# Reordering the per-turn work of the ScalarE and VectorE streams in the attention loop

A Trainium2 kernel in raw Bass, reviewed for correctness before it was run.

## The reference

~~~python
import math
import jax
import jax.numpy as jnp
from jax import lax
import numpy as np
D_MODEL = 2048
BATCH = 1
SEQ = 256
DEPTH = 2
DEC_BATCH = 1
DEC_SEQ = 512
PAST_LEN = 128
HEAD_DIM = 64
N_HEADS_TOTAL = D_MODEL // HEAD_DIM
H_C = N_HEADS_TOTAL // 4
H_A = (N_HEADS_TOTAL - H_C) // 2
H_B = N_HEADS_TOTAL - H_C - H_A
KV_A = H_A // 4
KV_B = H_B // 4
KV_C = H_C // 4
C_PATTERNS = ((128, 1), (512, 4), (2048, 16))
N_C_GROUPS = len(C_PATTERNS)
D_MIX = (H_A + H_B + H_C) * HEAD_DIM
BLOCK = 128
WIN_A = 128
GRID_W = 64
ROPE_THETA = 10000.0
T5_BUCKETS = 32
T5_MAX_DISTANCE = 1024
N_BIAS_HEADS = H_A + N_C_GROUPS * H_C
RMS_EPS = 1e-6
NEG_INF = -1e30
SPLIT_SIZES = (
    H_A * HEAD_DIM, KV_A * HEAD_DIM, KV_A * HEAD_DIM, H_A * HEAD_DIM,
    H_B * HEAD_DIM, KV_B * HEAD_DIM, KV_B * HEAD_DIM, H_B * HEAD_DIM,
    N_C_GROUPS * H_C * HEAD_DIM, N_C_GROUPS * KV_C * HEAD_DIM, N_C_GROUPS * KV_C * HEAD_DIM, H_C * HEAD_DIM,
)
D_IN_PROJ = sum(SPLIT_SIZES)
kernel_name = "hybrid_parallel_group_encoder"
def rms_norm(x, g):
    xf = x.astype(jnp.float32)
    xf = xf * lax.rsqrt(jnp.mean(xf * xf, axis=-1, keepdims=True) + RMS_EPS)
    return xf * g.astype(jnp.float32)
def t5_bucket(rel):
    half = T5_BUCKETS // 2
    max_exact = half // 2
    n = jnp.abs(rel)
    log_ratio = jnp.log(jnp.maximum(n, 1).astype(jnp.float32) / max_exact) / math.log(T5_MAX_DISTANCE / max_exact)
    large = jnp.minimum(max_exact + (log_ratio * (half - max_exact)).astype(jnp.int32), half - 1)
    return jnp.where(rel > 0, half, 0) + jnp.where(n < max_exact, n, large)
def rotate_axis(x, ang):
    n2 = x.shape[-1] // 2
    x1, x2 = x[..., :n2], x[..., n2:]
    c = jnp.cos(ang)[None, :, None, :]
    s = jnp.sin(ang)[None, :, None, :]
    return jnp.concatenate([x1 * c - x2 * s, x1 * s + x2 * c], axis=-1)
def axial_rope(x, ang_row, ang_col):
    half = HEAD_DIM // 2
    return jnp.concatenate([rotate_axis(x[..., :half], ang_row), rotate_axis(x[..., half:], ang_col)], axis=-1)
def window_sink_attention(q, k, v, sink, rel_bias):
    B, S = q.shape[0], q.shape[1]
    nb = S // BLOCK
    R = H_A // KV_A
    span = BLOCK + 2 * WIN_A
    qb = (q * HEAD_DIM ** -0.5).reshape(B, nb, BLOCK, KV_A, R, HEAD_DIM).transpose(1, 0, 2, 3, 4, 5)
    pad = ((0, 0), (WIN_A, WIN_A), (0, 0), (0, 0))
    kp = jnp.pad(k.astype(jnp.float32), pad)
    vp = jnp.pad(v.astype(jnp.float32), pad)
    rel = jnp.arange(span, dtype=jnp.int32)[None, :] - WIN_A - jnp.arange(BLOCK, dtype=jnp.int32)[:, None]
    band = jnp.abs(rel) <= WIN_A
    bias = rel_bias[t5_bucket(rel)][:, :, :H_A]
    bias = bias.transpose(2, 0, 1).reshape(KV_A, R, BLOCK, span).astype(jnp.float32)
    sink_l = sink.astype(jnp.float32).reshape(KV_A, R, 1)
    def one_block(args):
        qblk, start = args
        kb = lax.dynamic_slice_in_dim(kp, start, span, axis=1)
        vb = lax.dynamic_slice_in_dim(vp, start, span, axis=1)
        kpos = start - WIN_A + jnp.arange(span, dtype=jnp.int32)
        mask = band & ((kpos >= 0) & (kpos < S))[None, :]
        s = jnp.einsum('bqhrd,bkhd->bhrqk', qblk, kb) + bias
        s = jnp.where(mask, s, NEG_INF)
        m = jnp.maximum(jnp.max(s, axis=-1), sink_l)
        e = jnp.exp(s - m[..., None])
        denom = jnp.sum(e, axis=-1) + jnp.exp(sink_l - m)
        return jnp.einsum('bhrqk,bkhd->bqhrd', e / denom[..., None], vb)
    starts = jnp.arange(nb, dtype=jnp.int32) * BLOCK
    o = lax.map(one_block, (qb, starts))
    return o.transpose(1, 0, 2, 3, 4, 5).reshape(B, S, H_A * HEAD_DIM)
def global_axial_attention(q, k, v):
    B, S = q.shape[0], q.shape[1]
    nb = S // BLOCK
    R = H_B // KV_B
    qb = (q * HEAD_DIM ** -0.5).reshape(B, nb, BLOCK, KV_B, R, HEAD_DIM).transpose(1, 0, 2, 3, 4, 5)
    kf = k.astype(jnp.float32)
    vf = v.astype(jnp.float32)
    def one_block(qblk):
        s = jnp.einsum('bqhrd,bkhd->bhrqk', qblk, kf)
        p = jax.nn.softmax(s, axis=-1)
        return jnp.einsum('bhrqk,bkhd->bqhrd', p, vf)
    o = lax.map(one_block, qb)
    return o.transpose(1, 0, 2, 3, 4, 5).reshape(B, S, H_B * HEAD_DIM)
def dilated_mixture_attention(q, k, v, rel_bias):
    B, S = q.shape[0], q.shape[1]
    nb = S // BLOCK
    R = H_C // KV_C
    qb = (q * HEAD_DIM ** -0.5).reshape(B, nb, BLOCK, N_C_GROUPS, KV_C, R, HEAD_DIM).transpose(1, 0, 2, 3, 4, 5, 6)
    kf = k.astype(jnp.float32).reshape(B, S, N_C_GROUPS, KV_C, HEAD_DIM)
    vf = v.astype(jnp.float32).reshape(B, S, N_C_GROUPS, KV_C, HEAD_DIM)
    k_groups = [kf[:, :, g] for g in range(N_C_GROUPS)]
    v_groups = [vf[:, :, g] for g in range(N_C_GROUPS)]
    offsets, biases = [], []
    for g, (w, d) in enumerate(C_PATTERNS):
        radius = w // (2 * d)
        off = jnp.arange(-radius, radius + 1, dtype=jnp.int32) * d
        b = rel_bias[t5_bucket(off)][:, H_A + g * H_C: H_A + (g + 1) * H_C]
        biases.append(b.T.reshape(KV_C, R, 1, off.shape[0]).astype(jnp.float32))
        offsets.append(off)
    def one_block(args):
        qblk, start = args
        qpos = start + jnp.arange(BLOCK, dtype=jnp.int32)
        outs, lses = [], []
        for g in range(N_C_GROUPS):
            idx = qpos[:, None] + offsets[g][None, :]
            valid = (idx >= 0) & (idx < S)
            idxc = jnp.clip(idx, 0, S - 1)
            kg = k_groups[g][:, idxc]
            vg = v_groups[g][:, idxc]
            s = jnp.einsum('bqhrd,bqkhd->bhrqk', qblk[:, :, g], kg) + biases[g]
            s = jnp.where(valid[None, None, None], s, NEG_INF)
            lse = jax.nn.logsumexp(s, axis=-1)
            p = jnp.exp(s - lse[..., None])
            outs.append(jnp.einsum('bhrqk,bqkhd->bqhrd', p, vg))
            lses.append(lse)
        alpha = jax.nn.softmax(jnp.stack(lses, axis=0), axis=0).transpose(0, 1, 4, 2, 3)
        return jnp.sum(jnp.stack(outs, axis=0) * alpha[..., None], axis=0)
    starts = jnp.arange(nb, dtype=jnp.int32) * BLOCK
    o = lax.map(one_block, (qb, starts))
    return o.transpose(1, 0, 2, 3, 4, 5).reshape(B, S, H_C * HEAD_DIM)
def trunk(x, ln_g, w_in, q_norm_a, k_norm_a, sink_a, q_norm_b, k_norm_b, q_norm_c, k_norm_c, rel_bias, w_out):
    B, S = x.shape[0], x.shape[1]
    rows = S // GRID_W
    row = jnp.repeat(jnp.arange(rows, dtype=jnp.int32), GRID_W)
    col = jnp.arange(S, dtype=jnp.int32) % GRID_W
    n_freq = HEAD_DIM // 4
    inv_freq = ROPE_THETA ** (-jnp.arange(n_freq, dtype=jnp.float32) / n_freq)
    ang_row = row.astype(jnp.float32)[:, None] * inv_freq[None, :]
    ang_col = col.astype(jnp.float32)[:, None] * inv_freq[None, :]
    points = np.cumsum(SPLIT_SIZES)[:-1].tolist()
    def heads(t):
        return t.reshape(B, S, -1, HEAD_DIM)
    for l in range(DEPTH):
        h = rms_norm(x, ln_g[l]).astype(x.dtype)
        proj = jnp.einsum('bsd,de->bse', h, w_in[l])
        qa, ka, va, ga, qb, kb, vb, gb, qc, kc, vc, gc = jnp.split(proj, points, axis=-1)
        ya = window_sink_attention(rms_norm(heads(qa), q_norm_a[l]), rms_norm(heads(ka), k_norm_a[l]),
                                   heads(va), sink_a[l], rel_bias)
        yb = global_axial_attention(axial_rope(rms_norm(heads(qb), q_norm_b[l]), ang_row, ang_col),
                                    axial_rope(rms_norm(heads(kb), k_norm_b[l]), ang_row, ang_col),
                                    heads(vb))
        yc = dilated_mixture_attention(rms_norm(heads(qc), q_norm_c[l]), rms_norm(heads(kc), k_norm_c[l]),
                                       heads(vc), rel_bias)
        mix = jnp.concatenate([ya * jax.nn.silu(ga.astype(jnp.float32)),
                               yb * jax.nn.silu(gb.astype(jnp.float32)),
                               yc * jax.nn.silu(gc.astype(jnp.float32))], axis=-1).astype(x.dtype)
        x = x + jnp.einsum('bse,ed->bsd', mix, w_out[l]).astype(x.dtype)
    return x
def setup_inputs(seed: int = 0) -> dict:
    key = jax.random.key(seed)
    ks = jax.random.split(key, 13)
    f32 = jnp.float32
    return {
        "x_prompt": jax.random.normal(ks[0], (BATCH, SEQ, D_MODEL), f32),
        "x_sample": jax.random.normal(ks[1], (DEC_BATCH, DEC_SEQ, D_MODEL), f32),
        "ln_g": 1.0 + 0.05 * jax.random.normal(ks[2], (DEPTH, D_MODEL), f32),
        "w_in": jax.random.normal(ks[3], (DEPTH, D_MODEL, D_IN_PROJ), f32) * D_MODEL ** -0.5,
        "q_norm_a": 1.0 + 0.05 * jax.random.normal(ks[4], (DEPTH, HEAD_DIM), f32),
        "k_norm_a": 1.0 + 0.05 * jax.random.normal(ks[5], (DEPTH, HEAD_DIM), f32),
        "sink_a": 0.5 * jax.random.normal(ks[6], (DEPTH, H_A), f32),
        "q_norm_b": 1.0 + 0.05 * jax.random.normal(ks[7], (DEPTH, HEAD_DIM), f32),
        "k_norm_b": 1.0 + 0.05 * jax.random.normal(ks[8], (DEPTH, HEAD_DIM), f32),
        "q_norm_c": 1.0 + 0.05 * jax.random.normal(ks[9], (DEPTH, HEAD_DIM), f32),
        "k_norm_c": 1.0 + 0.05 * jax.random.normal(ks[10], (DEPTH, HEAD_DIM), f32),
        "rel_bias": 0.1 * jax.random.normal(ks[11], (T5_BUCKETS, N_BIAS_HEADS), f32),
        "w_out": jax.random.normal(ks[12], (DEPTH, D_MIX, D_MODEL), f32) * D_MIX ** -0.5,
    }
def reference(x_prompt, x_sample, ln_g, w_in, q_norm_a, k_norm_a, sink_a, q_norm_b, k_norm_b,
              q_norm_c, k_norm_c, rel_bias, w_out):
    y_prompt = trunk(x_prompt, ln_g, w_in, q_norm_a, k_norm_a, sink_a, q_norm_b, k_norm_b,
                     q_norm_c, k_norm_c, rel_bias, w_out)
    y_sample = trunk(x_sample, ln_g, w_in, q_norm_a, k_norm_a, sink_a, q_norm_b, k_norm_b,
                     q_norm_c, k_norm_c, rel_bias, w_out)
    return (y_prompt, y_sample)
_drawn_inputs = setup_inputs
def setup_inputs(seed=0):
    import zlib
    import numpy as np
    out = dict(_drawn_inputs(seed))
    spreads = {}
    factors = {'ln_g': 6.004,
     'q_norm_a': 8.0,
     'k_norm_a': 8.0,
     'sink_a': 8.0,
     'q_norm_b': 8.0,
     'k_norm_b': 8.0,
     'q_norm_c': 8.0,
     'k_norm_c': 8.0,
     'rel_bias': 8.0}
    for name, (base, spread) in spreads.items():
        noise = np.random.default_rng([zlib.crc32(name.encode()), seed]).standard_normal(out[name].shape)
        drawn = base * np.exp(spread * noise) if base else spread * noise
        out[name] = jnp.asarray(drawn.astype(out[name].dtype))
    for name, factor in factors.items():
        out[name] = (out[name] * factor).astype(out[name].dtype)
    return out
~~~

## The kernel before

This version passed the check below.

Parts that the change does not touch are left out, as marked.

~~~python
import itertools
import math
from contextlib import ExitStack
import numpy as np
import concourse.bass as bass
from concourse import mybir
F32 = mybir.dt.float32
F32R = mybir.dt.float32r
ALU = mybir.AluOpType
ACT = mybir.ActivationFunctionType
AX_X = mybir.AxisListType.X
P = 128
D = 2048
DEPTH = 2
SEQS = (256, 512)
TOKENS = sum(SEQS)
TT = TOKENS // P
SEQ_TILES = ((0, 2), (2, 6))
DH = 64
H_A, H_B, H_C = 12, 12, 8
KV_A, KV_B, KV_C = 3, 3, 2
NG_C = 3
C_PATTERNS = ((128, 1), (512, 4), (2048, 16))
WIN_A = 128
GRID_W = 64
N_FREQ = DH // 4
BUCKETS = 32
N_BIAS = H_A + NG_C * H_C
EPS = 1e-6
MASKED = 2.0 ** 100
UNIT_RUNS = (("q", "A", H_A), ("k", "A", KV_A), ("v", "A", KV_A), ("g", "A", H_A),
             ("q", "B", H_B), ("k", "B", KV_B), ("v", "B", KV_B), ("g", "B", H_B),
             ("q", "C", NG_C * H_C), ("k", "C", NG_C * KV_C), ("v", "C", NG_C * KV_C), ("g", "C", H_C))
UNITS = [(kind, mixer) for kind, mixer, n in UNIT_RUNS for _ in range(n)]
E = len(UNITS) * DH
KC = D // P
SLAB = 512
UPS = SLAB // DH
GATE_TILES = sum(kind == "g" for kind, _ in UNITS) * DH // P
NS_IN = (E - GATE_TILES * P) // SLAB
NS_OUT = D // SLAB
NS = NS_IN + NS_OUT
CHUNKS_IN = NS_IN * KC
KPC = SLAB // P
GATE_CHUNKS = KC // KPC
CHUNKS_GATE = GATE_TILES * GATE_CHUNKS
KH = KC // 2
TH = TT // 2
NH = NS_OUT // 2
PRODUCTS = (dict(a=((0, 0),), sign=0, sums=1, b=None, to=(((0, 1), 1), ((1, 1), 1))),
# ... lines 51 to 56 left out
SUMS = (((0, 0), (1, 1), 1), ((0, 1), (1, 1), -1), ((1, 0), (0, 0), -1), ((0, 0), (0, 1), 1), ((1, 0), (1, 1), 1))
N_PROD = len(PRODUCTS)
CHUNKS_OUT = N_PROD * KH * NH
CHUNKS = CHUNKS_IN + CHUNKS_GATE + CHUNKS_OUT
OUT0 = CHUNKS_IN + CHUNKS_GATE
OUT_BANKS = TH * NH
ACC_LAYER = NS_IN * TT + N_PROD * OUT_BANKS
def out_bank(p, b):
    return (p * OUT_BANKS + b) % 8
SPARE_BANK = min(set(range(8)) - {out_bank(N_PROD - 1, b) for b in range(OUT_BANKS)})
# ... lines 67 to 69 left out
ADDS = [(p, b, quadrant, sign) for p, x in enumerate(PRODUCTS) for b in range(OUT_BANKS) for quadrant, sign in x["to"]]
ADDED_BANK = {(p, b): max(i for i, x in enumerate(ADDS) if x[:2] == (p, b)) + 1 for p in range(N_PROD) for b in range(OUT_BANKS)}
def added_half(s, g):
    return max(i for i, (_, b, quadrant, _) in enumerate(ADDS) if quadrant[0] == g and quadrant_slab(quadrant, b // TH) == s) + 1
ADDED = [[added_half(s, g) for g in range(2)] for s in range(NS_OUT)]
ADD_AT = {}
for _i, (_p, _b, _, _) in enumerate(ADDS):
    ADD_AT.setdefault((_p + 1) * KH * NH - 1 + (0, 0, 0, 1, 1, 2)[_b], []).append(_i)
SUM_UNITS = KH * NH
SUM_SLOT = [18 + 7 * u for u in range(SUM_UNITS)]
SUM_OPS = [(u, i, SUM_SLOT[u] + 7 + i // 2) for u in range(SUM_UNITS) for i in range(len(SUMS))]
SUM_STORE = [x + 10 for x in SUM_SLOT]
HALF = TOKENS // 2
GAIN = {("q", "A"): 0, ("k", "A"): 1, ("q", "B"): 2, ("k", "B"): 3, ("q", "C"): 4, ("k", "C"): 5}
U_QA, U_KA, U_VA, U_GA, U_QB, U_KB, U_VB, U_GB, U_QC, U_KC, U_VC, U_GC = np.cumsum([0] + [n for _, _, n in UNIT_RUNS])[:-1].tolist()
def some(first, n):
    return list(range(first, first + n))
SLAB_UNITS = [some(U_QA, 8), some(U_QA + 8, 4) + some(U_KA, 3) + [U_KC], some(U_QB, 8), some(U_QB + 8, 4) + some(U_KB, 3) + [U_KC + 1],
# ... lines 88 to 99 left out
PLACE, BLOCKS, KHEADS, VHEADS = index_units()
INTERLEAVED = [5, 6, 7]
# ... lines 102 to 122 left out
RUNS = [runs_of(s) for s in range(NS_IN)]
HEAD_RUNS = [[r for r in RUNS[s] if r[0] in "qk"] for s in range(NS_IN)]
ROPE_RUNS = [[r for r in HEAD_RUNS[s] if r[1] == "B"] for s in range(NS_IN)]
# ... lines 126 to 134 left out
V_RUNS = [v_runs(s) for s in range(NS_IN)]
Y_SLOTS = 4
SLAB_BLOCKS = [sum(r[3] for r in HEAD_RUNS[s]) for s in range(NS_IN)]
SLAB_QUERIES = [sum(r[3] for r in HEAD_RUNS[s] if r[0] == "q") for s in range(NS_IN)]
assert all(n % 2 == 0 for n in SLAB_QUERIES)
STORES = [4 * ((q > 0) + (n > q)) for q, n in zip(SLAB_QUERIES, SLAB_BLOCKS)]
MAX_BLOCKS = max(SLAB_BLOCKS)
TABLE_W = (1, 1, 0, 0, 0, 0)
TABLE_REACH = [(WIN_A, 1, 1), (C_PATTERNS[0][0] // 2, 1, 1)] + [
    (w // 2, hi - lo, d) for w, d in C_PATTERNS[1:] for lo, hi in SEQ_TILES]
TABLE_COLS = [(2 * w + 1) * P for w in TABLE_W]
ROW_LEN = [c + P - 1 for c in TABLE_COLS]
ROW_AT = [sum(ROW_LEN[:i]) for i in range(len(TABLE_W))]
ROWS_ALL = sum(ROW_LEN)
BIAS_COLS = max(2 * TABLE_COLS[0], 4 * 2 * TABLE_COLS[2])
# ... lines 150 to 183 left out
ATT_UNITS = attention_units()
PART = 2 * DH + 4
# ... lines 186 to 199 left out
ITEMS, STEPS = attention_items()
N_ITEMS, N_STEPS = len(ITEMS), len(STEPS)
# ... lines 202 to 204 left out
N_PAIRS = sum(x["kind"] in "ABC" for x in ITEMS)
N_QUADS = sum(x["kind"] == "Q" for x in ITEMS)
N_MERGES = sum(x["kind"] == "C" for x in ITEMS)
N_TURNED = N_PAIRS - N_MERGES
PAIRS = [x for x in ITEMS if x["kind"] != "Q"]
MERGES = N_MERGES // TT
MERGE_END = [x["step"] for x in ITEMS if x["kind"] == "C" and x["t"] == TT - 1]
MIX_GROUPS = ((0, 4), (4, TT))
SUNK = np.cumsum([x["kind"] == "A" for x in STEPS]).tolist()
UNIT_FIRST = [min(i for i, it in enumerate(ITEMS) if it["u"] == u) for u in range(len(ATT_UNITS))]
CHUNK_ORDER = [ATT_UNITS[u]["chunk"] + hp for u in range(len(ATT_UNITS)) if ATT_UNITS[u]["kind"] != "Q" for hp in range(2)]
assert sorted(CHUNK_ORDER) == list(range(KC)) and all(a % 2 == 0 and b == a + 1 for a, b in zip(CHUNK_ORDER[::2], CHUNK_ORDER[1::2]))
TURNED_CHUNKS = [n for n, c in enumerate(CHUNK_ORDER) if c < (H_A + H_B) // 2]
BIAS_SETS = [(u, hp) for u, x in enumerate(ATT_UNITS) if x["kind"] != "B" for hp in ((None,) if x["kind"] == "Q" else (0, 1))]
BIAS_NO = {x: i for i, x in enumerate(BIAS_SETS)}
BIAS_LAST = [max(i for i, st in enumerate(STEPS) if (st["u"], st["hp"]) == x) for x in BIAS_SETS]
BIAS_FIRST_ITEM = [min(i for i, it in enumerate(ITEMS) if (it["u"], it["hp"]) == x) for x in BIAS_SETS]
UNIT_LAST = [max(i for i, st in enumerate(STEPS) if st["u"] == u) for u in range(len(ATT_UNITS))]
S_BANKS = 2
P_SLOTS = 4
P_COLS = 4 * P + 4
PT_BANKS = 2
PT_SLOTS = 4
Q_SLOTS = 4
KV_SLOTS = 2
PART_SLOTS = 8
STAT_SLOTS = 12
KEEP_SLOTS = 2
MIX_SLOTS = 2
GATE_SLOTS = 2
T_LAG = 3
V_LAG = 4
MIX_LAG = 5
NORM_LAG = 1
PAIR_LAG = 5
FOLD_LAG = 6
X_LAG = 7
KEEP_LAG = 5
ROW_START = 320
MIN_TURN = 1
EXP_TURN = 2
WEIGHT_TURN = 3
PARTS_TURN = 3
FRONT_TURN = 4
OWN_TURN = 6
MIX_TURNS = (8, 10)
# ... lines 251 to 255 left out
ACT_COPIES = np.cumsum([features_first(x) or on_act(i) for i, x in enumerate(STEPS)]).tolist()
DVE_COPIES = np.cumsum([features_first(x) or not on_act(i) for i, x in enumerate(STEPS)]).tolist()
NORMED = np.cumsum([features_first(x) for x in STEPS]).tolist()
SECTION = [max(j for j in range(i + 1) if j == 0 or features_first(STEPS[j]) != features_first(STEPS[j - 1])) for i in range(N_STEPS)]
UNIT_START = [min(i for i, st in enumerate(STEPS) if st["u"] == u) for u in range(len(ATT_UNITS))]
TURNED_UNITS = [u for u, x in enumerate(ATT_UNITS) if x["kind"] in "AB"]
VALUE_PLACE = dict(zip(TURNED_UNITS, (0, 1, 0, 0, 1, 0)))
VALUES_AT = {UNIT_START[u] + (0 if u - 1 in VALUE_PLACE and VALUE_PLACE[u - 1] != VALUE_PLACE[u] else PAIR_LAG): u for u in TURNED_UNITS}
W_RAW = 3
W_RING = 5
LEAD = 3
NORM_LEAD = 2
FRONT = NORM_LEAD * P
SQUARE_SLOTS = [2, 5, 8, 11]
OUT_LEAD = 4
A_RING = 4
A_TMP = 3
A_LEAD = 2
A_EARLY = 2
EARLY_TURN = BIAS_LAST[-1] + 12
EARLY_SPLIT = {EARLY_TURN + 12 + 3 * q: q for q in range(A_EARLY)}
NORM_EARLY = KH // 2
X_PLACE = (2, 3, 0, 1)
X_LOADS = (1, 2, 13, 14)
NEXT_ORDER = (4, 5, 2, 3, 0, 1)
NORM_ENTRY = {((N_PROD - 1) * KH + k + 3) * NH + 1: k for k in range(NORM_EARLY)}
SQUARE_ENTRY = {((N_PROD - 2) * KH + 3) * NH + n + n // 8: divmod(n, TT) for n in range(NH * TT)}
PER_LOAD = 2
RAW_SLOTS = TT
# ... lines 285 to 297 left out
POST = post_schedule()
HEAD_TILES = [(l, s, t) for l in range(DEPTH) for s in range(NS_IN) if HEAD_RUNS[s] for t in range(TT)]
ROPE_TILES = [(l, s, t) for l, s, t in HEAD_TILES if ROPE_RUNS[s]]
HEAD_AT = {x: i for i, x in enumerate(HEAD_TILES)}
ROPE_AT = {x: i for i, x in enumerate(ROPE_TILES)}
NORM_TILES = TT // 2
NORM_GROUPS = 2
# ... lines 305 to 313 left out
TURNS = turn_groups()
TURN_AT = {x[:4]: i for i, x in enumerate(TURNS)}
TURN_BANKS = 2
assert all(n % 2 == 0 for n in SLAB_BLOCKS) and [x[:3] for x in TURNS if x[1] != "norm"] == HEAD_TILES
NORM_AT = {x[:4]: i for i, x in enumerate([y for y in TURNS if y[1] == "norm"])}
PIECES = GATE_TILES * 2 * KC
PIECES_FIRST = 16
PIECES_LAST = 20
TAIL = 16
N_LOOP = N_STEPS + TAIL
# ... lines 324 to 335 left out
USERS = bank_users()
USER_AT = {x: p for p, x in enumerate(USERS)}
def piece_schedule():
    cost = [{"Q": 2}.get(st["kind"], 8) for st in STEPS]
    done, now, between = [], 0, PIECES - PIECES_FIRST - PIECES_LAST
    for i in range(N_LOOP):
# ... lines 342 to 348 left out
PIECES_BY = piece_schedule()
# ... lines 350 to 359 left out
SPLIT_TURN = {c: turn_of_piece(split_after(c)) + (1 if split_after(c) else 0) for c in range(LEAD, CHUNKS_GATE + LEAD)}
SPLIT_AT = at_turns(SPLIT_TURN.items())
LAST_PIECES = [(0, k) for k in range(KC // 2)]
for _k in range(KC):
    LAST_PIECES += [(1, _k)] + ([(0, _k + KC // 2)] if _k < KC // 2 else [])
PIECE_END = [[(2 * n + h + 1) * KC for h in range(2)] for n in range(GATE_TILES)]
PIECE_END[-1] = [(GATE_TILES - 1) * 2 * KC + LAST_PIECES.index((h, KC - 1)) + 1 for h in range(2)]
LAST_USE = [(GATE_TILES - 1) * 2 * KC + LAST_PIECES.index((1, k)) + 1 for k in range(KC)]
DRAIN_TURN = {(n, h): turn_of_piece(PIECE_END[n][h]) + 1 for n in range(GATE_TILES) for h in range(2)}
GATE_DRAIN_AT = at_turns(DRAIN_TURN.items())
TANH_AT = at_turns((x, turn + 1) for x, turn in DRAIN_TURN.items())
SILU_TURN = [DRAIN_TURN[n, 1] + 3 for n in range(GATE_TILES)]
CHUNK_LAST = [max(x["step"] for x in ITEMS if x["kind"] != "Q" and CHUNK_ORDER.index(x["unit"]["chunk"] + x["hp"]) == n) for n in range(KC)]
PRODUCT_TURN = [max(SILU_TURN[n], CHUNK_LAST[n] + (X_LAG if n in TURNED_CHUNKS else MIX_TURNS[-1])) + 1
                for n in range(GATE_TILES)]
PRODUCT_AT = at_turns(((n, h), turn + h) for n, turn in enumerate(PRODUCT_TURN) for h in range(2))
# ... lines 376 to 382 left out
FIRST_LOADS = W_RAW
GATE_LOADS_AT = at_items((m, SPLIT_TURN[PER_LOAD * (m - W_RAW) + PER_LOAD - 1] + 1 if PER_LOAD * (m - W_RAW) + PER_LOAD - 1 >= LEAD else 0)
                         for m in range(W_RAW, CHUNKS_GATE // PER_LOAD + W_RAW))
MIX_STORES_AT = at_items((n, PRODUCT_TURN[n] + 2) for n in range(GATE_TILES))
PARTS_AT = at_items((i, x["step"] + MIX_LAG) for i, x in enumerate(ITEMS) if x["kind"] == "Q")
KEYS_AT = at_items((u, UNIT_LAST[u - KV_SLOTS] + 1) for u in range(KV_SLOTS, len(ATT_UNITS)))
VALUES_IN_AT = at_items((u, UNIT_LAST[u - KV_SLOTS] + PAIR_LAG + 1) for u in range(KV_SLOTS, len(ATT_UNITS)))
MERGE_IN_AT = at_items((mc, end - 2 * TT + 1 + PAIR_LAG + 1 if mc == 0 else MERGE_END[mc - 1] + OWN_TURN + 2) for mc, end in enumerate(MERGE_END))
BIASES_AT = at_items((b, BIAS_LAST[b - 2] + 1) for b in range(2, len(BIAS_SETS)))
EARLY_AT = at_items((q, EARLY_TURN) for q in range(A_EARLY))
def build(nc, x_prompt, x_sample, ln_g, w_in, q_norm_a, k_norm_a, sink_a, q_norm_b, k_norm_b,
          q_norm_c, k_norm_c, rel_bias, w_out, selector, rope, identity, y_prompt, y_sample):
    with ExitStack() as ctx:
        def dram(name, shape):
            return nc.dram_tensor(name, shape, F32, kind="Internal").ap()
        def sem(name):
            return ctx.enter_context(nc.semaphore(name))
# ... lines 400 to 523 left out
        bank = [ctx.enter_context(nc.psum_tensor(f"bank{i}", [P, SLAB], F32)) for i in range(8)]
# ... lines 525 to 675 left out
        def weight_pieces(l, load):
            c = load * PER_LOAD
            if c < CHUNKS_IN:
                s, k = divmod(c, KC)
                rows = slice(k * P, (k + PER_LOAD) * P)
# ... lines 681 to 691 left out
        def gate_weights(l, load):
            tile, part = divmod(load * PER_LOAD - CHUNKS_IN, GATE_CHUNKS)
            chunk = CHUNK_ORDER[tile]
            first = (U_GA, U_GB, U_GC)[(chunk >= H_A // 2) + (chunk >= (H_A + H_B) // 2)]
# ... lines 696 to 698 left out
        LOADS = CHUNKS // PER_LOAD
        LOADS_OUT = OUT0 // PER_LOAD
        def heads_before(l):
            return sum(1 for x in HEAD_TILES if x[0] < l)
        def chunk_used(eng, n):
            l, c = divmod(n, CHUNKS)
            if CHUNKS_IN <= c < OUT0:
                gate_chunk_used(eng, l, c - CHUNKS_IN)
                return
            if c >= OUT0:
# ... lines 709 to 744 left out
        def tokens_of(tensor, k, t, interleaved):
            first, step = token_order(t, interleaved)
            return tensor[:, k, first:first + step * (P - 1) + 1:step]
        def ends_pair(i):
            return 0 <= i < N_STEPS and STEPS[i]["last"] and features_first(STEPS[i])
        def ends_quad(i):
            return 0 <= i < N_STEPS and STEPS[i]["kind"] == "Q"
        def ends_merge(i):
            return 0 <= i < N_STEPS and STEPS[i]["last"] and STEPS[i]["kind"] == "C"
        def v_stores_through(l, s, t):
# ... lines 755 to 793 left out
        def _(sp):
# ... lines 795 to 798 left out
            def load_weights(l, m):
                n = l * LOADS + m
                if n >= W_RAW:
                    sp.wait_ge(w_lo_done, PER_LOAD * (n - W_RAW) + PER_LOAD)
                if CHUNKS_IN <= m * PER_LOAD < OUT0:
                    sp.dma_start(w_raw[:, n % W_RAW, :, :].rearrange("p j (k n) -> p (j k) n", n=P), gate_weights(l, m))\
                        .then_inc(w_loaded[n % W_RAW], 16)
# ... lines 806 to 814 left out
            def stores(l, slot):
                for step, s, t in POST.get(slot, ()):
                    if step == "sums" and V_RUNS[s]:
                        store_values(l, s, t)
# ... lines 819 to 965 left out
            for l in range(DEPTH):
                if l == 0:
# ... lines 968 to 980 left out
                    sp.dma_start(bias_rows, rows_sb[:]).then_inc(rows_stored, 16)
                for slot in range(CHUNKS_IN + 1):
                    if slot % PER_LOAD == 0 and slot < CHUNKS_IN:
                        load_weights(l, slot // PER_LOAD + W_RAW)
                    if slot == KC:
# ... lines 986 to 1006 left out
                for it in range(Q_SLOTS, N_ITEMS + 1):
                    if it < N_ITEMS:
                        load_item(l, it)
                    for i in PARTS_AT.get(it, ()):
                        store_part(l, i)
                    for u in KEYS_AT.get(it, ()):
                        load_keys(l, u)
                    for u in VALUES_IN_AT.get(it, ()):
                        load_values(l, u)
                    for b in BIASES_AT.get(it, ()):
                        load_bias(l, b)
                    for mc in MERGE_IN_AT.get(it, ()):
                        load_parts(l, mc)
                    for m in GATE_LOADS_AT.get(it, ()):
                        load_weights(l, CHUNKS_IN // PER_LOAD + m)
                    for q in EARLY_AT.get(it, ()):
                        load_early(l, q)
                    if it == N_ITEMS:
                        for n in (*range(A_EARLY, KH), *range(A_EARLY)):
                            load_mixed(l, n)
                    for n in MIX_STORES_AT.get(it, ()):
                        if n < KC - 1:
                            store_mixed(l, n)
# ... lines 1030 to 1059 left out
        def _(pe):
# ... lines 1061 to 1155 left out
            def gate_piece(l, p):
# ... lines 1157 to 1161 left out
                part, kk = divmod(k, KPC)
                n = l * CHUNKS + CHUNKS_IN + tile * GATE_CHUNKS + part
                if h == 0 and kk == 0:
                    pe.wait_ge(w_lo_done, n + 1)
# ... lines 1166 to 1260 left out
            for l in range(DEPTH):
                if l == 0:
# ... lines 1263 to 1266 left out
                    bias_row_pieces()
                for slot in range(CHUNKS_IN):
                    if l == 0 and slot + NORM_LEAD < KC:
                        norm_turns(0, slot + NORM_LEAD)
                    project_chunk(l, slot)
                    if l > 0 and slot < KC - NORM_EARLY:
                        norm_turns(l, NORM_EARLY + slot)
                    for step, s, t in POST.get(slot, ()):
                        if step == "turn":
                            head_turns(l, s, t)
# ... lines 1277 to 1281 left out
                for i in range(N_LOOP):
# ... lines 1283 to 1285 left out
                    for p in range(first, end):
                        gate_piece(l, p)
                    if ends_pair(i - PAIR_LAG):
                        pair_pv(l, i - PAIR_LAG)
                    if 0 <= i - T_LAG < N_STEPS:
                        p_turn(l, i - T_LAG)
                    if 0 <= i - V_LAG < N_STEPS and not features_first(STEPS[i - V_LAG]):
                        pv(l, i - V_LAG)
# ... lines 1294 to 1301 left out
        def _(act):
# ... lines 1303 to 1359 left out
            def head_hi(l, s, t):
# ... lines 1361 to 1365 left out
                nc.scalar.copy(hi, src).then_inc(turned_hi, 1)
            def exp_step(l, i):
                st = STEPS[i]
                n = l * N_STEPS + i
# ... lines 1370 to 1388 left out
                nc.scalar.activation(dst, src, ACT.Exp, bias=minus_max[:, s, r:r + 1], scale=-1.0,
                                     accum_out=denom[:, s, r:r + 1]).then_inc(exped, 1)
            def pt_copy(l, i):
                if features_first(STEPS[i]):
                    src, dst = turned_views(act, l, i, pt_hi)
# ... lines 1394 to 1396 left out
            def values_hi(l, u):
# ... lines 1398 to 1410 left out
                nc.scalar.copy(v_split[VALUE_PLACE[u]][:, :, 0:DH], v_t[:, kv, :, :]).then_inc(v_hi_done, 1)
            def fold_pair(l, i):
                item = ITEMS[STEPS[i]["item"]]
                n = l * N_TURNED + item["turned_no"]
# ... lines 1415 to 1419 left out
                nc.scalar.copy(fold[:], user_bank((item["kind"], STEPS[i]["item"]))[DH:P, 0:2 * P]).then_inc(folded, 1)
            def keep(l, it):
                item = ITEMS[it]
                m = l * MERGES + item["merge_no"] // TT
# ... lines 1424 to 1441 left out
                at = 2 * (l * GATE_TILES + n) + h
                act.wait_ge(gate_scaled, at + 1)
                if at >= 1:
                    act.wait_ge(gate_done, at)
                nc.scalar.activation(tanh_t[:], gate_t[:, at // 2 % GATE_SLOTS, h * HALF:(h + 1) * HALF], ACT.Tanh)\
                    .then_inc(gate_tanh, 1)
            def a_hi_part(l, q):
                n = l * N_PROD * KH + q
                _, v = a_source(q)
                hi, _ = a_places(q)
                if q < A_EARLY:
                    act.wait_ge(early_loaded, 16 * A_EARLY * (l + 1))
                elif PRODUCTS[q // KH]["sign"]:
                    act.wait_ge(a_added, l * a_sums_through(N_PROD * KH - 1) + a_sums_through(q))
                else:
                    a_loaded(act, l, q)
                if q >= A_RING:
                    out_chunk_used(act, l, (q - A_RING) * NH + NH - 1)
                elif q >= A_EARLY:
                    act.wait_ge(gated, 2 * ((l + 1) * GATE_TILES - (A_RING - 1 - q)))
                nc.scalar.copy(hi, v).then_inc(a_hi_done, 1)
            for l in range(DEPTH):
                if l == 0:
                    for k in range(NORM_LEAD):
                        norm_hi_parts(0, k)
                    for c in range(LEAD):
                        split_hi(0, c)
                for slot in range(CHUNKS_IN + 1):
                    if l == 0 and slot + NORM_LEAD < KC:
                        norm_hi_parts(0, slot + NORM_LEAD)
                    if slot < CHUNKS_IN and not (l > 0 and slot < OUT_LEAD - LEAD):
                        split_hi(l, slot + LEAD)
                    if l == 0 and slot in SQUARE_SLOTS:
                        norm_squares(0, SQUARE_SLOTS.index(slot))
                    if l > 0 and 0 <= slot - 1 < KC - NORM_EARLY:
                        norm_hi_parts(l, NORM_EARLY + slot - 1)
                    if l > 0 and slot in (3, 7):
                        norm_squares(l, NH + slot // 4)
                    for step, s, t in POST.get(slot, ()):
                        if step == "drain":
                            drain(l, s, t)
                    for step, s, t in POST.get(slot, ()):
                        if step == "sums" and HEAD_RUNS[s]:
                            squares(l, s, t)
                        if step == "store" and HEAD_RUNS[s]:
                            head_hi(l, s, t)
                heads_in_dram(act, l)
                for i in range(N_LOOP):
                    for c in SPLIT_AT.get(i, ()):
                        split_hi(l, CHUNKS_IN + c)
                    if i in VALUES_AT:
                        values_hi(l, VALUES_AT[i])
                    if ends_pair(i - FOLD_LAG):
                        fold_pair(l, i - FOLD_LAG)
                    if ends_merge(i - KEEP_LAG):
                        keep(l, STEPS[i - KEEP_LAG]["item"])
                    if 0 <= i - T_LAG < N_STEPS:
                        pt_copy(l, i - T_LAG)
                    if i < N_STEPS:
                        exp_step(l, i)
                    for mc, _ in merge_turns(i, EXP_TURN):
                        merge_exp(l, mc)
                    for n, h in TANH_AT.get(i, ()):
                        gate_tanh_half(l, n, h)
                    if i in EARLY_SPLIT:
                        a_hi_part(l, EARLY_SPLIT[i])
                    for mc, g in mix_turns(i):
                        mix_copy(l, mc, g)
                for e in range(CHUNKS_OUT):
                    q, h = divmod(e, NH)
                    for c in out_splits(e):
                        if l + 1 < DEPTH or c < CHUNKS_OUT:
                            split_hi(l, OUT0 + c)
                    if h == 0 and q + A_LEAD < N_PROD * KH:
                        a_hi_part(l, q + A_LEAD)
                    if l + 1 < DEPTH:
                        if e in SQUARE_ENTRY:
                            norm_squares(l + 1, *SQUARE_ENTRY[e])
                        if e in NORM_ENTRY:
                            norm_hi_parts(l + 1, NORM_ENTRY[e])
        @block.vector
        def _(dve):
            nc.vector.memset(rb_sb[BUCKETS:BUCKETS + 1, :], 1.0).then_inc(set_dve, 1)
            dve.wait_ge(ln_turned, 1)
            nc.vector.tensor_copy(ln_cols[:], acc[5][:, 0:DEPTH * KC]).then_inc(ln_copied, 1)
            dve.wait_ge(ln_copied, 1)
            def copy_bias_rows():
                for i in range(ROW_PIECES):
                    a, b = i * SLAB, min(ROWS_ALL, (i + 1) * SLAB)
                    dve.wait_ge(rows_done, i + 1)
                    nc.vector.tensor_copy(rows_sb[:, a:b], acc[ROW_BANK + i][0:N_BIAS, 0:b - a]).then_inc(rows_copied, 1)
                nc.vector.tensor_scalar(sinks[:], sinks[:], -1.0, None, ALU.mult).then_inc(set_dve, 1)
                dve.wait_ge(set_dve, 2)
            def scale_gains(l):
                dve.wait_ge(gains_loaded, 16 * 6 * (l + 1))
                v = gains[:, 0:6:2, :]
                nc.vector.tensor_scalar(v, v, -float(DH) ** -0.5, None, ALU.mult).then_inc(gains_scaled, 1)
            def split_lo(l, c):
                n = l * CHUNKS + c
                load, j = divmod(n, PER_LOAD)
                dve.wait_ge(w_hi_done, n + 1)
                nc.vector.tensor_tensor(w_lo[:, n % W_RING, :], w_raw[:, load % W_RAW, j, :],
                                        w_hi[:, n % W_RING, :].bitcast(F32), ALU.subtract).then_inc(w_lo_done, 1)
            def norm_lo_parts(l, k):
                if l == 0 and k == KC // 2:
                    dve.wait_ge(rows_stored, 16)
                for g in range(NORM_GROUPS):
                    i = TURN_AT[l, "norm", k, g]
# ... lines 1550 to 1601 left out
            def find_minima(l, i):
# ... lines 1603 to 1641 left out
                nc.vector.tensor_tensor_reduce(prob[:, n % P_SLOTS, 0:width], src[:, 0:width],
                                               bass.AP(table, last_col, [[BIAS_COLS, P], [-1, width]]),
                                               1.0, first, ALU.add, ALU.min, least).then_inc(biased, 1)
            def pt_copy(l, i):
                if features_first(STEPS[i]):
                    dve.wait_ge(pt_act, l * ACT_COPIES[-1] + ACT_COPIES[i])
# ... lines 1648 to 1652 left out
            def invert(l, i):
# ... lines 1654 to 1657 left out
                nc.vector.reciprocal(v, v).then_inc(recips, 1)
            def values_lo(l, u):
                kv, _ = kv_place(l, u)
                dve.wait_ge(v_hi_done, l * len(TURNED_UNITS) + TURNED_UNITS.index(u) + 1)
# ... lines 1662 to 1664 left out
            def add_folded(l, i):
# ... lines 1666 to 1679 left out
                ins.then_inc(mixed, 1)
            def take_part(l, it):
                q = l * N_QUADS + ITEMS[it]["quad_no"]
                dve.wait_ge(pv_done, l * N_STEPS + ITEMS[it]["step"] + 1)
# ... lines 1684 to 1769 left out
                hi, lo = a_places(q)
                dve.wait_ge(a_hi_done, l * N_PROD * KH + q + 1)
                nc.vector.tensor_tensor(lo, v, hi.bitcast(F32), ALU.subtract).then_inc(a_lo_done, 1)
            def add_product(l, i):
                p, b, quadrant, sign = ADDS[i]
                h, t = divmod(b, TH)
                s, t = quadrant_slab(quadrant, h), quadrant[0] * TH + t
                dve.wait_ge(acc_done, l * ACC_LAYER + NS_IN * TT + p * OUT_BANKS + b + 1)
                dve.wait_ge(x_loaded[s], 32 * (l + 2))
                old = [n for n in range(i) if ADDS[n][2] == quadrant and ADDS[n][1] == b]
                if old:
                    dve.wait_ge(out_added, l * len(ADDS) + old[-1] + 1)
                v = x_cols[:, X_PLACE[s], t, :]
                if sign > 0:
                    nc.vector.tensor_tensor(v, bank[out_bank(p, b)][:], v, ALU.add).then_inc(out_added, 1)
                else:
                    nc.vector.tensor_tensor(v, v, bank[out_bank(p, b)][:], ALU.subtract).then_inc(out_added, 1)
            for l in range(DEPTH):
                if l == 0:
                    for k in range(NORM_LEAD):
                        norm_lo_parts(0, k)
                    split_lo(0, 0)
                    copy_bias_rows()
                    for c in range(1, LEAD):
                        split_lo(0, c)
                for slot in range(CHUNKS_IN + 1):
                    if l == 0 and slot + NORM_LEAD < KC:
                        norm_lo_parts(0, slot + NORM_LEAD)
                    if slot < CHUNKS_IN and not (l > 0 and slot < OUT_LEAD - LEAD):
                        split_lo(l, slot + LEAD)
                    if l > 0 and 0 <= slot - 1 < KC - NORM_EARLY:
                        norm_lo_parts(l, NORM_EARLY + slot - 1)
                    if slot == KC - 2:
                        scale_gains(l)
                    for u, i, at in SUM_OPS:
                        if slot == at:
                            sum_weights(l, u, i)
                    for step, s, t in POST.get(slot, ()):
                        if step == "sums" and HEAD_RUNS[s]:
                            sums(l, s, t)
                        if step == "scale" and HEAD_RUNS[s]:
                            scale(l, s, t)
                        if step == "rope" and (l, s, t) in ROPE_AT:
                            rotate(l, s, t)
                        if step == "store" and HEAD_RUNS[s]:
                            head_lo(l, s, t)
                heads_in_dram(dve, l)
                for i in range(N_LOOP):
                    for c in SPLIT_AT.get(i, ()):
                        split_lo(l, CHUNKS_IN + c)
                    if ends_quad(i - MIX_LAG):
                        take_part(l, STEPS[i - MIX_LAG]["item"])
                    if i in VALUES_AT:
                        values_lo(l, VALUES_AT[i])
                    if 0 <= i - NORM_LAG < N_STEPS and features_first(STEPS[i - NORM_LAG]):
                        invert(l, i - NORM_LAG)
                    if i < N_STEPS:
                        find_minima(l, i)
                    if 0 <= i - T_LAG < N_STEPS:
                        pt_copy(l, i - T_LAG)
                    for mc, _ in merge_turns(i, MIN_TURN):
                        merge_minima(l, mc)
                    for mc, _ in merge_turns(i, WEIGHT_TURN):
                        merge_weights(l, mc)
                    for mc, _ in merge_turns(i, FRONT_TURN):
                        merge_first(l, mc)
                    for mc, h in merge_turns(i, OWN_TURN, 2):
                        merge_own(l, mc, h)
                    if ends_pair(i - FOLD_LAG):
                        add_folded(l, i - FOLD_LAG)
                    for n, h in GATE_DRAIN_AT.get(i, ()):
                        scale_gate(l, n, h)
                    if i in EARLY_SPLIT:
                        a_lo_part(l, EARLY_SPLIT[i])
                for e in range(CHUNKS_OUT):
                    q, h = divmod(e, NH)
                    for i in ADD_AT.get(e, ()):
                        add_product(l, i)
                    for c in out_splits(e):
                        if l + 1 < DEPTH or c < CHUNKS_OUT:
                            split_lo(l, OUT0 + c)
                    if h == 0 and q + A_LEAD + 1 < N_PROD * KH and PRODUCTS[(q + A_LEAD + 1) // KH]["sign"]:
                        a_add_part(l, q + A_LEAD + 1)
                    if h == 1 and q + A_LEAD < N_PROD * KH:
                        a_lo_part(l, q + A_LEAD)
                    if l + 1 < DEPTH and e in NORM_ENTRY:
                        norm_lo_parts(l + 1, NORM_ENTRY[e])
                for e in range(CHUNKS_OUT, CHUNKS_OUT + 3):
                    for i in ADD_AT.get(e, ()):
                        add_product(l, i)
        @block.gpsimd
        def _(pool):
            nc.gpsimd.memset(half[:], -0.5)
            nc.gpsimd.memset(minus_one[:], -1.0).then_inc(rstd_chain, 1)
            pool.wait_ge(rstd_chain, 1)
            pool.wait_ge(set_dve, 1)
            pool.wait_ge(set_loaded, SET_LOADS)
            nc.gpsimd.tensor_copy(rb_hi[:], rb_sb[:]).then_inc(rb_split, 1)
            pool.wait_ge(rb_split, 1)
            nc.gpsimd.tensor_tensor(rb_lo[:], rb_sb[:], rb_hi[:].bitcast(F32), ALU.subtract).then_inc(rb_split, 1)
            for i in range(ROW_PIECES):
                a, b = i * SLAB, min(ROWS_ALL, (i + 1) * SLAB)
                nc.gpsimd.tensor_copy(sel_sb[:, a:b], sel_raw[:, a:b]).then_inc(rb_split, 1)
            def norm_rstd(l):
                pool.wait_ge(x_squared, (l + 1) * NS_OUT * TT)
                if l > 0:
                    pool.wait_ge(acc_copied, l * NS_IN * TT)
                    pool.wait_ge(x_rstd_stored, 16 * l)
                v = x_stat[:, 0, :]
                nc.gpsimd.tensor_tensor(x_sums[:, :, 0:2], x_sums[:, :, 0:2], x_sums[:, :, 2:4], ALU.add).then_inc(x_chain, 1)
                pool.wait_ge(x_chain, 4 * l + 1)
                nc.gpsimd.tensor_tensor(v, x_sums[:, :, 0], x_sums[:, :, 1], ALU.add).then_inc(x_chain, 1)
                pool.wait_ge(x_chain, 4 * l + 2)
                nc.gpsimd.tensor_scalar(v, v, 1.0 / D, EPS, ALU.mult, ALU.add).then_inc(x_chain, 1)
                pool.wait_ge(x_chain, 4 * l + 3)
                nc.gpsimd.tensor_tensor(v, v, half[:, 0:TT], ALU.pow).then_inc(x_chain, 1)
            def head_rstd(l, s, t):
                n = HEAD_AT[l, s, t]
                a, b = head_cols(s)
                v = stats[:, t, 0:(b - a) // DH]
                pool.wait_ge(summed, n + 1)
# ... lines 1891 to 1939 left out
            for l in range(DEPTH):
                norm_rstd(l)
                pool.wait_ge(gains_scaled, l + 1)
                for slot in range(CHUNKS_IN):
                    for step, s, t in POST.get(slot, ()):
                        if step == "sums" and HEAD_RUNS[s]:
                            head_rstd(l, s, t)
                        if step == "scale" and HEAD_RUNS[s]:
                            gain(l, s, t)
                for i in range(N_LOOP):
                    if 0 <= i - NORM_LAG < N_STEPS and features_first(STEPS[i - NORM_LAG]):
                        normalise(l, i - NORM_LAG)
                    for mc, stage in merge_turns(i, PARTS_TURN, 2):
                        merge_back(l, mc, stage)
                    for n, h in TANH_AT.get(i, ()):
                        gate_silu(l, n, h)
                    for n, h in PRODUCT_AT.get(i, ()):
                        gate_product(l, n, h)
ROW_PIECES = -(-ROWS_ALL // SLAB)
ROW_BANK = TT - ROW_PIECES
SET_LOADS = 16 * 3
V_STORES = TT * sum(len(V_RUNS[s]) for s in range(NS_IN))
V_BEFORE_LAST = TT * sum(len(V_RUNS[s]) for s in range(NS_IN - 1))
X_STORES = 2 * NH + 3 * NH
LAYER_TURNS = [sum(1 for x in TURNS if x[0] <= l) for l in range(DEPTH)]
OUT_FREE = [max(x for (p, b), x in ADDED_BANK.items() if out_bank(p, b) == at) for at in range(8)]
MIXED_FREE = [max(p * KH + k % KH + 1 for p, x in enumerate(PRODUCTS) if k // KH in [kh for _, kh in x["a"]]) for k in range(KC)]
def out_splits(e):
    return range(e + LEAD if e == 0 else e + OUT_LEAD, e + OUT_LEAD + 1)
def load_counts():
    counts, now = [], [0] * W_RAW
    for n in range(DEPTH * CHUNKS // PER_LOAD):
        c = n * PER_LOAD % CHUNKS
        now[n % W_RAW] += 16 * (len(pieces_of(c // KC)) if c < CHUNKS_IN else 1)
        counts.append(now[n % W_RAW])
    return counts
LOAD_COUNT = load_counts()
_INS = ["x_prompt", "x_sample", "ln_g", "w_in", "q_norm_a", "k_norm_a", "sink_a", "q_norm_b", "k_norm_b",
        "q_norm_c", "k_norm_c", "rel_bias", "w_out"]
def kernel(**inputs):
# ... lines 1980 to 1988 left out
    for name, a in arrays.items():
        args.append(nc.dram_tensor(name, a.shape, F32, kind="ExternalInput").ap())
    outs = [("y_prompt", (1, SEQS[0], D)), ("y_sample", (1, SEQS[1], D))]
    for name, shape in outs:
        args.append(nc.dram_tensor(name, shape, F32, kind="ExternalOutput").ap())
# ... lines 1994 to 1997 left out
~~~

## The change

The change moves the work that gates the next softmax step to the front of each attention turn. On ScalarE the output banks are released first (`keep`, `fold_pair`), and `exp_step` runs before the copy of the turned probabilities. On VectorE `invert` and `find_minima` lead the turn, the weight and value splits follow, and `pt_copy` moves near the end so that it does not stall on ScalarE's high half. No instruction, semaphore or buffer is added or removed; the aim is a shorter critical path per turn.

~~~diff
--- before.py
+++ after.py
@@ -1486,20 +1486,20 @@
                         if step == "store" and HEAD_RUNS[s]:
                             head_hi(l, s, t)
                 heads_in_dram(act, l)
                 for i in range(N_LOOP):
+                    if ends_merge(i - KEEP_LAG):
+                        keep(l, STEPS[i - KEEP_LAG]["item"])
+                    if ends_pair(i - FOLD_LAG):
+                        fold_pair(l, i - FOLD_LAG)
                     for c in SPLIT_AT.get(i, ()):
                         split_hi(l, CHUNKS_IN + c)
                     if i in VALUES_AT:
                         values_hi(l, VALUES_AT[i])
-                    if ends_pair(i - FOLD_LAG):
-                        fold_pair(l, i - FOLD_LAG)
-                    if ends_merge(i - KEEP_LAG):
-                        keep(l, STEPS[i - KEEP_LAG]["item"])
+                    if i < N_STEPS:
+                        exp_step(l, i)
                     if 0 <= i - T_LAG < N_STEPS:
                         pt_copy(l, i - T_LAG)
-                    if i < N_STEPS:
-                        exp_step(l, i)
                     for mc, _ in merge_turns(i, EXP_TURN):
                         merge_exp(l, mc)
                     for n, h in TANH_AT.get(i, ()):
                         gate_tanh_half(l, n, h)
@@ -1814,20 +1814,18 @@
                         if step == "store" and HEAD_RUNS[s]:
                             head_lo(l, s, t)
                 heads_in_dram(dve, l)
                 for i in range(N_LOOP):
-                    for c in SPLIT_AT.get(i, ()):
-                        split_lo(l, CHUNKS_IN + c)
-                    if ends_quad(i - MIX_LAG):
-                        take_part(l, STEPS[i - MIX_LAG]["item"])
-                    if i in VALUES_AT:
-                        values_lo(l, VALUES_AT[i])
                     if 0 <= i - NORM_LAG < N_STEPS and features_first(STEPS[i - NORM_LAG]):
                         invert(l, i - NORM_LAG)
                     if i < N_STEPS:
                         find_minima(l, i)
-                    if 0 <= i - T_LAG < N_STEPS:
-                        pt_copy(l, i - T_LAG)
+                    if ends_quad(i - MIX_LAG):
+                        take_part(l, STEPS[i - MIX_LAG]["item"])
+                    for c in SPLIT_AT.get(i, ()):
+                        split_lo(l, CHUNKS_IN + c)
+                    if i in VALUES_AT:
+                        values_lo(l, VALUES_AT[i])
                     for mc, _ in merge_turns(i, MIN_TURN):
                         merge_minima(l, mc)
                     for mc, _ in merge_turns(i, WEIGHT_TURN):
                         merge_weights(l, mc)
@@ -1838,8 +1836,10 @@
                     if ends_pair(i - FOLD_LAG):
                         add_folded(l, i - FOLD_LAG)
                     for n, h in GATE_DRAIN_AT.get(i, ()):
                         scale_gate(l, n, h)
+                    if 0 <= i - T_LAG < N_STEPS:
+                        pt_copy(l, i - T_LAG)
                     if i in EARLY_SPLIT:
                         a_lo_part(l, EARLY_SPLIT[i])
                 for e in range(CHUNKS_OUT):
                     q, h = divmod(e, NH)
~~~

## The check

The check is the build for the chip, then a run in the instruction-level simulator with its race detector on. The run must end, and the outputs must be finite and agree with the reference within bounds. The ways it can end:

A. it passes
B. a data race: two accesses to the same memory (SBUF, PSUM or DRAM) that nothing orders, a PSUM bank conflict among them
C. a semaphore race: a wait that different increments can meet, or an increment or clear that is not ordered with a wait and can change what the wait sees
D. deadlock or hang: instructions wait on each other for ever, whether the build finds the cycle, the simulator stops, or the run times out
E. NaN or inf turns up in an output or on the way
F. wrong values: finite, but they differ from the reference by more than the check allows
G. a read of memory that was never written or still holds another tile's data, or an access out of bounds
H. the build refuses the kernel: no space, an operand or instruction that the hardware rules do not allow, or a check of the builder such as low-precision accumulation
I. the chip stops the program with an error

## The review, before the run

Only program order on two in-order streams changes. The questions are therefore whether a wait now sits ahead of the work that satisfies it, and whether an ordering that was implied has been lost.

**Semaphore counts.** Each helper keeps its own sequence, so `pt_act`, `exped`, `biased`, `w_hi_done`, `w_lo_done`, `v_hi_done` and `folded` rise in the same order as before. In the VectorE turn, `take_part`, the merges and `add_folded` keep their relative order, so counts against `mixed` are unaffected. Safe.

**`exp_step(i)` before `pt_copy(i-3)` on ScalarE.** `exp_step(i)` needs `find_minima(i)`, which needs the scores of step i. `pt_copy(i-3)` needs `p_turn(l, i - T_LAG)`, issued in PE turn i. Nothing earlier on PE can need that copy, because the old order would then have hung too. With `P_SLOTS = 4`, the slot written at step i was last read by `p_turn(i-4)`, in PE turn i-1. Safe.

**VectorE `pt_copy` near the end.** For turned steps it waits on `pt_act`. ScalarE produces that after `exp_step(i)`, whose input `find_minima(i)` now comes earlier on VectorE. `pv(i-4)` needs the copy made in turn i-1. No cycle.

**`keep` and `fold_pair` first.** They need `pv(i-5)` and `pair_pv(i-6)`, both in PE turn i-1. The single `fold` buffer is consumed by `add_folded` in an earlier turn. Swapping the two touches different items. Safe.

**Statistics and values.** `find_minima(i)` now precedes `take_part(i-5)`, but `PART_SLOTS = 8` keeps their slots apart. `values_lo` still follows `values_hi` through `v_hi_done`, and the consuming `pair_pv` trails by `PAIR_LAG`. No bank gains a second reader, and the arithmetic is unchanged.

**Weight splits in steady state.** A gate tile has 4 chunks in a ring of `W_RING = 5`. Tile t+1 part 1 reuses the slot of tile t part 0. That slot is released after piece 32t+20 and the new chunk is needed at piece 32t+36, so there are 16 pieces of slack. Moving `split_lo` behind `find_minima(i)` costs nothing there.

**Weight splits in turn 0: the least trusted place.** The projection loop runs `split_lo(l, slot + LEAD)` with `LEAD = 3`, so only gate chunks 0, 1 and 2 are split before attention. Chunk 3's ring predecessor is a projection chunk. Its `SPLIT_TURN` therefore appears to be 0, through the `(1 if split_after(c) else 0)` term.

`PIECES_FIRST = 16` puts pieces 0..15 at the start. They are tile 0, half 0, k = 0..15, and k = 12 is part 3. There `gate_piece` does `pe.wait_ge(w_lo_done, n + 1)` for chunk 3.

Before the change, VectorE ran `split_lo` for chunk 3 at the top of turn 0. Now `find_minima(l, 0)` comes first and needs the scores of step 0. If PE issues the first 16 pieces ahead of those scores, a cycle closes:
- PE stops at piece 12 waiting for `w_lo_done`.
- VectorE stops in `find_minima(0)` waiting for the scores.
- The `split_lo` that would free PE sits behind `find_minima(0)`.

ScalarE's `split_hi` still precedes `exp_step`, but that does not help the low half.

The PE lines that fix this order are not shown: five lines before the loop and three at its top. If scores come first, the new order is live and the version passes. The purpose of a 16-piece opening block argues the other way. Those pieces do not depend on the attention loads, so they suit the wait for heads to be stored to DRAM and loaded back. Placed after the first scores, they would delay step 1 behind a long run of matmuls. Pieces ahead of the scores is the likelier reading.

**Lost implied ordering.** `find_minima` no longer inherits the waits of `take_part` and the splits from its own turn, nor `add_folded` those of `pt_copy`. The visible helpers carry explicit waits, so a race is a small residual.

A 36%, B 6%, C 1%, D 52%, E 1%, F 2%, G 1%, H 1%, I 0%.

Forecast: D

## The result

The version deadlocked.

~~~text
DeadlockException: Deadlock detected!
simulate(): machine quiescent with 54 timeline(s) still parked — deadlock:
  core 0 I-21740: parked on DeviceAcquire { device: Engine { engine: Activation, component: WAIT_STAGE }, role: OTHER, parts: DeviceParts { mask: 65535, mode: 0 } }
  core 0 I-21740: parked on SemWait { wait: SyncWait { sync_type: semaphore, id: 194, ant_name: Some("biased"), wait_mode: sem_ge_imm, wait_value: Some(1), wait_reg: None }, receive_overhead_ns: 8 }
  core 0 I-21741: parked on DeviceAcquire { device: Engine { engine: Activation, component: WAIT_STAGE }, role: OTHER, parts: DeviceParts { mask: 65535, mode: 0 } }
  core 0 I-21742: parked on DeviceAcquire { device: Engine { engine: Activation, component: WAIT_STAGE }, role: OTHER, parts: DeviceParts { mask: 65535, mode: 0 } }
  core 0 I-21743: parked on DeviceAcquire { device: Engine { engine: Activation, component: WAIT_STAGE }, role: OTHER, parts: DeviceParts { mask: 65535, mode: 0 } }
  core 0 I-21745: parked on DeviceAcquire { device: Engine { engine: Activation, component: WAIT_STAGE }, role: OTHER, parts: DeviceParts { mask: 65535, mode: 0 } }
  core 0 I-21746: parked on DeviceAcquire { device: Engine { engine: Activation, component: WAIT_STAGE }, role: OTHER, parts: DeviceParts { mask: 65535, mode: 0 } }
  core 0 I-21747: parked on DeviceAcquire { device: Engine { engine: Activation, component: ISSUE_QUEUE }, role: OTHER, parts: DeviceParts { mask: 65535, mode: 0 } }
  core 0 I-21747: parked on DeviceAcquire { device: Engine { engine: Activation, component: SEQ }, role: OTHER, parts: DeviceParts { mask: 65535, mode: 0 } }
  core 0 I-28286: parked on SemWait { wait: SyncWait { sync_type: semaphore, id: 193, ant_name: Some("scored"), wait_mode: sem_ge_imm, wait_value: Some(1), wait_reg: None }, receive_overhead_ns: 11 }
  core 0 I-36935: parked on SemWait { wait: SyncWait { sync_type: semaphore, id: 153, ant_name: Some("gate_tanh"), wait_mode: sem_ge_imm, wait_value: Some(1), wait_reg: None }, receive_overhead_ns: 35 }
  core 0 I-36937: parked on DeviceAcquire { device: Engine { engine: Pool, component: WAIT_STAGE }, role: OTHER, parts: DeviceParts { mask: 65535, mode: 0 } }
  core 0 I-36939: parked on DeviceAcquire { device: Engine { engine: Pool, component: WAIT_STAGE }, role: OTHER, parts: DeviceParts { mask: 65535, mode: 0 } }
  core 0 I-36941: parked on DeviceAcquire { device: Engine { engine: Pool, component: WAIT_STAGE }, role: OTHER, parts: DeviceParts { mask: 65535, mode: 0 } }
[cut]
~~~

## The repair

A later version passed the same check. Against the failing version:

~~~diff
--- before.py
+++ after.py
@@ -1480,25 +1480,28 @@
                     for step, s, t in POST.get(slot, ()):
                         if step == "drain":
                             drain(l, s, t)
                     for step, s, t in POST.get(slot, ()):
                         if step == "sums" and HEAD_RUNS[s]:
                             squares(l, s, t)
                         if step == "store" and HEAD_RUNS[s]:
                             head_hi(l, s, t)
                 heads_in_dram(act, l)
+                for c in SPLIT_AT[0]:
+                    split_hi(l, CHUNKS_IN + c)
                 for i in range(N_LOOP):
                     if ends_merge(i - KEEP_LAG):
                         keep(l, STEPS[i - KEEP_LAG]["item"])
                     if ends_pair(i - FOLD_LAG):
                         fold_pair(l, i - FOLD_LAG)
-                    for c in SPLIT_AT.get(i, ()):
-                        split_hi(l, CHUNKS_IN + c)
+                    if i > 0:
+                        for c in SPLIT_AT.get(i, ()):
+                            split_hi(l, CHUNKS_IN + c)
                     if i in VALUES_AT:
                         values_hi(l, VALUES_AT[i])
                     if i < N_STEPS:
                         exp_step(l, i)
                     if 0 <= i - T_LAG < N_STEPS:
                         pt_copy(l, i - T_LAG)
                     for mc, _ in merge_turns(i, EXP_TURN):
                         merge_exp(l, mc)
                     for n, h in TANH_AT.get(i, ()):
@@ -1808,27 +1811,30 @@
                         if step == "sums" and HEAD_RUNS[s]:
                             sums(l, s, t)
                         if step == "scale" and HEAD_RUNS[s]:
                             scale(l, s, t)
                         if step == "rope" and (l, s, t) in ROPE_AT:
                             rotate(l, s, t)
                         if step == "store" and HEAD_RUNS[s]:
                             head_lo(l, s, t)
                 heads_in_dram(dve, l)
+                for c in SPLIT_AT[0]:
+                    split_lo(l, CHUNKS_IN + c)
                 for i in range(N_LOOP):
                     if 0 <= i - NORM_LAG < N_STEPS and features_first(STEPS[i - NORM_LAG]):
                         invert(l, i - NORM_LAG)
                     if i < N_STEPS:
                         find_minima(l, i)
                     if ends_quad(i - MIX_LAG):
                         take_part(l, STEPS[i - MIX_LAG]["item"])
-                    for c in SPLIT_AT.get(i, ()):
-                        split_lo(l, CHUNKS_IN + c)
+                    if i > 0:
+                        for c in SPLIT_AT.get(i, ()):
+                            split_lo(l, CHUNKS_IN + c)
                     if i in VALUES_AT:
                         values_lo(l, VALUES_AT[i])
                     for mc, _ in merge_turns(i, MIN_TURN):
                         merge_minima(l, mc)
                     for mc, _ in merge_turns(i, WEIGHT_TURN):
                         merge_weights(l, mc)
                     for mc, _ in merge_turns(i, FRONT_TURN):
                         merge_first(l, mc)
                     for mc, h in merge_turns(i, OWN_TURN, 2):
~~~

## Which parts matter

Each of these was run through the same check:

- only the part of the repair at lines 1489 to 1489 (from `for i in range(N_LOOP):`) of the failing version: failed with a data race ("RaceCondition: Single-core race (core 0) / WRITE(w_hi_66) without proper synchronization with prior op WRITE(w_hi_66) which is Activation instruction #354, but this WRITE is only synchronized with Activation instructions through #344. / Prior Instruction I-21735 : ACT TensorCopy wait:S[w_used]>=135 out=[dt.float32r@w_hi_66_set+1024:[[2560, 128], [1, 512]]] in=[dt.float32@w_raw_65_set+1536:[[3072, 128], [1, 512]]]  update:S[w_hi_done]++1")
- only the part of the repair at lines 1817 to 1817 (from `for i in range(N_LOOP):`) of the failing version: failed with a data race ("RaceCondition: Single-core race (core 0) / WRITE(w_lo_67) without proper synchronization with prior op WRITE(w_lo_67) which is DVE instruction #461, but this WRITE is only synchronized with DVE instructions through #460. / Prior Instruction I-28287 : DVE TensorTensor wait:S[w_hi_done]>=149 out=[dt.float32r@w_lo_67_set+1536:[[2560, 128], [1, 512]]] in=[dt.float32@w_raw_65_set+2048:[[3072, 128], [1, 512]], dt.float32@w_hi_66_set+1536:[[2560, 128], [1, 512]]] op=AluOpType.subtract  update:S[w_lo_done]++1")
- the repair without its part at lines 1494 to 1495 (from `for c in SPLIT_AT.get(i, ()):`) of the failing version: failed with a data race ("RaceCondition: Single-core race (core 0) / WRITE(w_hi_66) without proper synchronization with prior op WRITE(w_hi_66) which is Activation instruction #354, but this WRITE is only synchronized with Activation instructions through #344. / Prior Instruction I-21735 : ACT TensorCopy wait:S[w_used]>=135 out=[dt.float32r@w_hi_66_set+1024:[[2560, 128], [1, 512]]] in=[dt.float32@w_raw_65_set+1536:[[3072, 128], [1, 512]]]  update:S[w_hi_done]++1")
- the repair without its part at lines 1824 to 1825 (from `for c in SPLIT_AT.get(i, ()):`) of the failing version: failed with a data race ("RaceCondition: Single-core race (core 0) / WRITE(w_lo_67) without proper synchronization with prior op WRITE(w_lo_67) which is DVE instruction #461, but this WRITE is only synchronized with DVE instructions through #460. / Prior Instruction I-28287 : DVE TensorTensor wait:S[w_hi_done]>=149 out=[dt.float32r@w_lo_67_set+1536:[[2560, 128], [1, 512]]] in=[dt.float32@w_raw_65_set+2048:[[3072, 128], [1, 512]], dt.float32@w_hi_66_set+1536:[[2560, 128], [1, 512]]] op=AluOpType.subtract  update:S[w_lo_done]++1")
- only the part of the repair at lines 1494 to 1495 (from `for c in SPLIT_AT.get(i, ()):`) of the failing version: deadlocked, as before
- only the part of the repair at lines 1824 to 1825 (from `for c in SPLIT_AT.get(i, ()):`) of the failing version: deadlocked, as before

## Why

**The fault.** In the changed VectorE turn, `find_minima(l, i)` stands ahead of `for c in SPLIT_AT.get(i, ()): split_lo(l, CHUNKS_IN + c)`. In turn 0 this puts a wait for TensorE's first scores in front of work that TensorE needs before it makes them.

**The count, layer 0.**
- `UNITS` has 104 entries, so E = 6656. There are 16 gate tiles, NS_IN = 9 and CHUNKS_IN = 144.
- The projection loop ends with `split_lo(l, slot + LEAD)` at slot 143, which is chunk 146. `w_lo_done` then stands at 147.
- `PIECE_END[0][0]` is 16, so the first `PIECES_FIRST = 16` pieces are tile 0, half 0. With `KPC = 4`, piece 12 opens part 3, which is chunk 147.
- There `pe.wait_ge(w_lo_done, n + 1)` asks for 148. Only the turn-0 splits can supply it.

**Code order.**
- On TensorE, the opening pieces must come before the scores of step 0. The lines that issue the scores are left out.
- On VectorE, `find_minima(0)` comes before the split of chunk 147. `invert` emits nothing in turn 0.
- On ScalarE, the turn-0 `split_hi` comes before `exp_step(0)`.

**Who waits for whom.** VectorE waits on `scored` >= 1, which TensorE holds. TensorE waits on `w_lo_done` >= 148, which VectorE holds behind that very wait. ScalarE waits on `biased` >= 1, which `find_minima` raises, and GpSimd waits on `gate_tanh` >= 1. Those two are consequences.

**The repair.** The cure is the VectorE pair: `for c in SPLIT_AT[0]: split_lo(...)` before the loop, and `if i > 0` inside it. This restores the old order in turn 0, with the splits ahead of `find_minima(0)`. It removes the cycle itself; it does not silence a check.

The two parts belong together.
- Without the guard at lines 1824 to 1825, turn 0 splits the same chunks twice. The detector reports the `w_lo` rewrite. Its prior write waits for `w_hi_done` >= 149, so it is chunk 148, and 148 % 5 = 3 matches offset 1536.
- With that guard alone, the turn-0 low splits vanish and the program deadlocks.

That race message also says the rewrite is ordered only through VectorE instruction #460, and the write of chunk 148 is #461. This fits TensorE having waited for chunk 147, but not 148, before it raised `scored`.

**What has nothing to do with it.** The ScalarE pair appears to change nothing. In turn 0, `ends_merge(-5)` and `ends_pair(-6)` are false, so `split_hi` was already first. Hoisting it emits the same sequence. Adding the hoist without its guard only creates a double write (the `w_hi_66` races), and the guard without the hoist leaves the deadlock. The VectorE pair alone should therefore be enough: not run.

`exp_step` before `pt_copy`, the late `pt_copy`, the early `keep` and `fold_pair`, and splits behind `find_minima` in later turns all remain in the version that passed.

**Not settled.** The dump is cut and shows no TensorE line, so the park on `w_lo_done` is inferred from the count and the repair. No run shows whether the opening pieces are issued before the loop or at the top of turn 0.

## On a chip

Yes, it would hang on a chip as well: the cycle lies in semaphore waits and in the order of instructions on VectorE and on TensorE, and the Trainium skill (TensorE: Matmul & The Clock Gate) describes VectorE's queue as strict FIFO and TensorE's matmuls as staying in program order. The skill page Debugging Trainium Hangs lists an unsatisfiable set of semaphore waits as a cause of kernel hangs. No chip run is shown.

## The review in hindsight

The forecast was right, and so was the cause. The deciding step was the count at the start of the loop: "only gate chunks 0, 1 and 2 are split before attention", set against piece 12, where "`gate_piece` does `pe.wait_ge(w_lo_done, n + 1)` for chunk 3". It treated turn 0 apart from the steady state, where it found 16 pieces of slack, and it named all three members of the cycle before the run.

The main link it could not close was whether TensorE issues the opening pieces ahead of the first scores. It said that those lines are not shown and judged from the purpose of the block. The park on `scored` >= 1 and the repair bear that judgement out.

It also noted that `split_hi` still precedes `exp_step` on ScalarE, which explains why the ScalarE part of the repair appears to change nothing. There is no real flaw.

## What to carry to other kernels

When work is reordered inside one engine's loop body, check the first trip separately from the steady state. Ring slack that covers later trips may not exist where the prologue has prepared only part of what the other engine consumes. For each wait moved forward, list the increments now behind it and ask whether the engine being waited for needs one of them first. When work is hoisted out of the loop, take it out of the trip it came from, since the runs with only one half either raced or deadlocked.
